# A change to a kernel

A Trainium2 kernel in Tile. Each change is traced through the code before it is run; then its result is given, and at the end why.

## The inputs

From the reference program:

~~~python
D_MODEL = 1024
BATCH = 1
SEQ = 256
DEPTH = 1
MEM_LEN = 256
DA_HEADS = 4
DA_HEAD_DIM = 64
DA_V_DIM = 2 * DA_HEAD_DIM
DA_QK_WIDTH = DA_HEADS * 2 * DA_HEAD_DIM
DA_WIDTH = DA_HEADS * DA_V_DIM
RW_HEADS = 4
RW_HEAD_DIM = 64
RW_WIDTH = RW_HEADS * RW_HEAD_DIM
RW_DECAY_LORA = 64
RW_AAA_LORA = 64
RW_GATE_LORA = 128
RW_COLS = 3 * RW_WIDTH + RW_DECAY_LORA + RW_AAA_LORA + RW_GATE_LORA
MEM_HEADS = 4
MEM_HEAD_DIM = 64
MEM_WIDTH = MEM_HEADS * MEM_HEAD_DIM
D_MIX = DA_WIDTH + RW_WIDTH + MEM_WIDTH
D_IN = 2 * DA_QK_WIDTH + DA_WIDTH + RW_COLS + MEM_WIDTH
Q_BLOCK = 128
N_GROUPS = 4
EXPERTS_PER_GROUP = 4
N_EXPERTS = N_GROUPS * EXPERTS_PER_GROUP
TOP_K_IN_GROUP = 2
D_EXPERT = 512
RMS_EPS = 1e-6
RW_GN_EPS = 64e-5
MASK_VALUE = -1e30
DEPTH_2 = 2
HEAD_DIM = 64
N_HEADS = D_MODEL // HEAD_DIM
A_HEADS = N_HEADS // 2
A_BRANCHES = ((128, 1), (512, 4), (2048, 16))
B_HEADS = N_HEADS - A_HEADS
B_Q_RANK = D_MODEL // 4
IDX_HEADS = 8
IDX_DIM = 32
TOPK_MAX = 256
def setup_inputs(seed=0):
    out = dict(first_inputs(seed))
    for name, value in second_inputs(seed + 1).items():
        if name != "x":
            out[name + "_2"] = value
    return out
def setup_inputs(seed=0):
    import zlib
    import numpy as np
    out = dict(_drawn_inputs(seed))
    spreads = {}
    factors = {'da_lambda_q2': 2.722,
     'da_lambda_k2': 22.514,
     'rw_w2': 22.561,
     'rw_k_k': 23.313,
     'rw_k_a': 3.92,
     'rw_gn_w': 18.435,
     'rw_gn_b': 29.231,
     'mem_norm': 7.357,
     'mem_q_norm': 7.652,
     'mem_k_norm': 8.0,
     'b_group_router': 15.965,
     'b_expert_router': 30.75,
     'final_g_2': 23.823,
     'hyb_cq_g_2': 49.007,
     'swa_sinks_2': 11.321,
     'da_q_norm': 8.0,
     'da_k_norm': 5.717,
     'da_lambda_q1': 46.376,
     'da_lambda_k1': 64.0,
     'da_subln': 6.274,
     'ffn_norm': 6.031,
     'norm_g_2': 2.695,
     'rel_bias_table_2': 3.867}
    for name, (base, spread) in spreads.items():
        noise = np.random.default_rng([zlib.crc32(name.encode()), seed]).standard_normal(out[name].shape)
        drawn = base * np.exp(spread * noise) if base else spread * noise
        out[name] = jnp.asarray(drawn.astype(out[name].dtype))
    for name, factor in factors.items():
        out[name] = (out[name] * factor).astype(out[name].dtype)
    return out
~~~

## The kernel

This version passes the check below. Parts that the changes do not touch are left out, as marked.

~~~python
import itertools
import math
from contextlib import ExitStack, contextmanager
import numpy as np
import concourse.bacc as _bacc
import concourse.bass as bass
import concourse.tile as _tile
from concourse import mybir
from concourse.bass_utils import run_bass_kernel_spmd as _run
F32 = mybir.dt.float32
F32R = mybir.dt.float32r
BF16 = mybir.dt.bfloat16
I32 = mybir.dt.int32
# ... lines 14 to 19 left out
T = 256
# ... lines 21 to 23 left out
class Net:
    def __init__(self, ctx, tc, I):
        self.ctx, self.tc, self.nc, self.I = ctx, tc, tc.nc, I
        nc = self.nc
        self.const = ctx.enter_context(tc.tile_pool(name="const", bufs=1))
        self.wk = ctx.enter_context(tc.tile_pool(name="wk", bufs=2))
        self.dram = ctx.enter_context(tc.tile_pool(name="dram", bufs=1, space=DRAM))
        self.raw0 = ctx.enter_context(tc.tile_pool(name="raw0", bufs=RAW))
# ... lines 32 to 38 left out
    def banks(self, **count):
        self.nbank = count
        with self.tc.tile_pool(name=self.nm("pp"), bufs=1, space=PSUM) as self.pp:
# ... lines 42 to 50 left out
    def setup(self):
        nc = self.nc
        self.ident = self.const.tile([128, 128], F32, name="ident")
# ... lines 54 to 56 left out
        self.mhalf = self.const.tile([128, 1], F32, name="mhalf")
        nc.gpsimd.memset(self.mhalf, -0.5)
        self.cols = self.const.tile([128, NCOL], F32, name="cols")
        nc.scalar.dma_start(self.cols, self.I["cols"])
# ... lines 61 to 66 left out
        r = next(self.ring).tile([128, 4096], F32, name=self.nm("raw"), tag="raw")
# ... lines 68 to 72 left out
        hi = self.wsp.tile([128, 1024], F32R, name=self.nm("wh"), tag="wh")
# ... lines 74 to 87 left out
    def prep(self, h, gain):
        nc = self.nc
        xh = self.wk.tile([128, 8, T], F32R, name=self.nm("xh"), tag="xh", bufs=1)
        xl = self.wk.tile([128, 8, T], F32R, name=self.nm("xl"), tag="xl", bufs=1)
        rs = []
        for t in range(2):
            for a in range(2):
# ... lines 95 to 102 left out
                dh = xh[:, a * 4:a * 4 + 4, t * 128:(t + 1) * 128]
                nc.scalar.copy(dh, xf)
                nc.vector.tensor_sub(xl[:, a * 4:a * 4 + 4, t * 128:(t + 1) * 128], xf, dh.bitcast(F32))
# ... lines 106 to 109 left out
        return xh, xl, rs
    def proj2(self, w, ncol, xh, xl, first):
# ... lines 112 to 115 left out
        def one(t, k):
# ... lines 117 to 119 left out
            self.mm3(out[t][:, :ncol], (xh[:, k, ts], xl[:, k, ts]), (hi[:, s], lo[:, s]), k == 0, k == 7)
# ... lines 121 to 134 left out
                pools += [st.enter_context(self.tc.tile_pool(name=self.nm("raw"), bufs=extra))] * extra
# ... lines 136 to 140 left out
    def phase(self):
        with self.tc.tile_pool(name=self.nm("ph"), bufs=2) as p:
            self.ph = p
# ... lines 144 to 146 left out
    def ffn(self, h, idx):
        nc = self.nc
        xh, xl, rs = self.prep(h, f"ffn_g{idx}")
        hh = self.ph.tile([128, 22, T], F32R, name=self.nm("hh"), tag="hh", bufs=1)
        hl = self.ph.tile([128, 22, T], F32R, name=self.nm("hl"), tag="hl", bufs=1)
        wsrc = self.I[f"ffn{idx}"]
        for j in range(6):
            n = 512 if j < 5 else 256
            if j < 5:
                wg = self.load(wsrc[2 * j])
                g = self.proj2(wg, 512, xh, xl, j == 0)
                wu = self.load(wsrc[2 * j + 1])
                u = self.proj2(wu, 512, xh, xl, j == 0)
            else:
                wgu = self.load(wsrc[10])
                g = self.proj2(wgu[:, :2048], 256, xh, xl, False)
                u = self.proj2(wgu[:, 2048:], 256, xh, xl, False)
            for t in range(2):
                s = self.ph.tile([128, 512], F32, name=self.nm("s"), tag="s")
                nc.scalar.activation(s[:, :n], g[t][:, :n], AF.Silu, scale=rs[t])
                m = self.ph.tile([128, 512], F32, name=self.nm("m"), tag="m")
# ... lines 168 to 173 left out
                nc.scalar.copy(dh, p3)
                nc.vector.tensor_sub(hl[:, 4 * j:4 * j + n // 128, t * 128:(t + 1) * 128], p3, dh.bitcast(F32))
        y = [[self.acc(), self.acc()] for _ in range(2)]
        hn = h
        for b in range(6):
            nk = 4 if b < 5 else 2
            wd = self.load(wsrc[11 + b][:, :nk * 1024])
            parts = [self.split(wd[:, i * 1024:(i + 1) * 1024]) for i in range(nk)]
            def one(t, i, a):
                k = 4 * b + i
                ts = slice(t * 128, (t + 1) * 128)
                s = slice(a * 512, (a + 1) * 512)
                self.mm3(y[t][a], (hh[:, k, ts], hl[:, k, ts]), (parts[i][0][:, s], parts[i][1][:, s]), k == 0, k == 21)
            if b < 5:
                for i in range(nk):
                    for t in range(2):
                        for a in range(2):
                            one(t, i, a)
            else:
                for t in range(2):
                    for a in range(2):
                        for i in range(nk):
                            one(t, i, a)
                        s = slice(a * 512, (a + 1) * 512)
# ... lines 198 to 211 stand in the diff
        src = bass.AP(v.tensor, v.offset + h0 * BL, [[1, 128], [BL, 4], [1, T]])
        self.nc.scalar.dma_start(b, src)
        return b
    def row_bc(self, cols):
        nc = self.nc
        ps = self.trp()
        for t in range(2):
            nc.tensor.transpose(ps[:, t * 128:(t + 1) * 128], cols[t].to_broadcast([128, 128]), self.ident)
        bc = self.wk.tile([128, T], F32, name=self.nm("bc"), tag="bc", bufs=2)
        nc.scalar.copy(bc, ps[:, :T])
        return bc
    def by_k(self, w, n, nk=8):
        kk = 1024 // n
        ps = [self.split(w[:, k * n:min(k + kk, nk) * n]) for k in range(0, nk, kk)]
        def get(k, c0, c1):
            hi, lo = ps[k // kk]
            s = slice((k % kk) * n + c0, (k % kk) * n + c1)
            return hi[:, s], lo[:, s]
        return get
    def by_col(self, w, c, nk=8):
        hi, lo = self.split(w[:, c * nk * 128:(c + 1) * nk * 128])
        def get(k, c0, c1):
            return hi[:, k * 128 + c0:k * 128 + c1], lo[:, k * 128 + c0:k * 128 + c1]
        return get
    def projT(self, get, xh, xl, nk=8, c0=0):
        ps = self.acc()
        for k in range(nk):
            self.mm3(ps[:, :T], get(k, c0, c0 + 128), (xh[:, k, :], xl[:, k, :]), k == 0, k == nk - 1)
        return ps
    def projN(self, get, c0, n, xh, xl):
        out = [self.acc(), self.acc()]
        for k in range(8):
            for t in range(2):
                ts = slice(t * 128, (t + 1) * 128)
                self.mm3(out[t][:, :n], (xh[:, k, ts], xl[:, k, ts]), get(k, c0, c0 + n), k == 0, k == 7)
        return out
    def attn_scores(self, qT, kT, biases, sink=None, raw=False):
        nc, wk = self.nc, self.ph
        out, dens = [], []
        for e in range(2):
            r = slice(64 * e, 64 * e + 64)
            ps = self.acc()
            nc.tensor.matmul(ps[:, 0:128], qT[r, 0:128], kT[r, 0:128], start=True, stop=True)
            nc.tensor.matmul(ps[:, 128:384], qT[r, 128:256], kT[r, :], start=True, stop=True)
# ... lines 256 to 274 left out
    def attn_out(self, s2, v, vcol, oh, ol, j):
        nc, wk = self.nc, self.ph
# ... lines 277 to 287 left out
        nc.scalar.copy(oh[:, j, :], po[:, :T])
        nc.vector.tensor_sub(ol[:, j, :], po[:, :T], oh[:, j, :].bitcast(F32))
# ... lines 290 to 296 left out
    def out_proj(self, wsrc, oh, ol, h):
# ... lines 298 to 300 left out
        for b in range(2):
            wd = self.load(wsrc[b])
            parts = [self.split(wd[:, i * 1024:(i + 1) * 1024]) for i in range(4)]
            def one(t, i, a):
# ... lines 305 to 307 left out
                self.mm3(y[t][a], (oh[:, k, ts], ol[:, k, ts]), (parts[i][0][:, s], parts[i][1][:, s]), k == 0, k == 7)
# ... lines 309 to 321 left out
    def o_tiles(self):
        return [self.ph.tile([128, 8, T], F32R, name=self.nm("o" + c), tag="o" + c, bufs=1) for c in "hl"]
    def evac_rows(self, ps, bc, scale, tag, bufs):
        x = self.ph.tile([128, T], F32, name=self.nm(tag), tag=tag, bufs=bufs)
        self.nc.vector.scalar_tensor_tensor(x, ps[:, :T], scale, bc, OP.mult, OP.mult)
# ... lines 327 to 329 left out
    def swa(self, h):
        nc = self.nc
        W = self.I["swa"]
        xh, xl, rs = self.prep(h, "swa_g")
        bc = self.row_bc(rs)
        w0 = self.load(W[0])
        kT = [self.evac_rows(self.projT(self.by_col(w0, i), xh, xl), bc, 1.0, "kT", 2) for i in range(2)]
        v = self.natural(self.projN(self.by_col(w0, 2), 0, 128, xh, xl), 128, rs, "vs")
        oh, ol = self.o_tiles()
        raws, bias = {}, {}
        def first(j):
# ... lines 341 to 343 left out
            if c == 0:
                raws[g] = self.load(W[1 + g])
            qT = self.evac_rows(self.projT(self.by_col(raws[g], c), xh, xl), bc, 0.125, "qT", 2)
            return self.attn_scores(qT, kT[g], [self.head_bias(bias[0], 2 * (j % 2) + e) for e in range(2)],
                                    self.col("sinks", 2 * j, 2))
        self.staggered(8, first, lambda j, s2: self.attn_out(s2, v, [64 * (j // 4)] * 2, oh, ol, j))
        return self.out_proj(W[3:5], oh, ol, h)
    def natural(self, ps, n, rs, tag):
        out = []
        for t in range(2):
            x = self.sb([n], tag) if tag in ("dq", "dk", "dv", "mq", "mkv") else self.ph.tile(
# ... lines 355 to 358 left out
    def hyb(self, h):
        nc, wk = self.nc, self.ph
        W = self.I["hyb"]
# ... lines 362 to 365 left out
        xh, xl, rs = self.prep(h, "hyb_g")
        bc = self.row_bc(rs)
        w0 = self.load(self.I["hyb_c"])
        cw = self.natural(self.projN(self.by_k(w0, 264), 0, 264, xh, xl), 264, rs, "cw")
        kiT = self.evac_rows(self.projT(self.by_col(w0[:, 8 * 264:], 0), xh, xl), bc, 1.0, "kiT", 1)
        wq = self.load(self.I["hyb_q"])
# ... lines 372 to 430 left out
        oh, ol = self.o_tiles()
        va = self.natural(self.projN(self.by_k(self.load(W[0]), 512), 0, 512, xh, xl), 512, rs, "va")
        raws, bias = {}, {}
        def first_a(j):
            if j % 2 == 0:
                raws[0] = self.load(W[1 + j // 2])
                bias[0] = self.load_bias(2 * j)
            c = 2 * (j % 2)
            qT = self.evac_rows(self.projT(self.by_col(raws[0], c), xh, xl), bc, 0.125, "qa", 2)
            kT = self.evac_rows(self.projT(self.by_col(raws[0], c + 1), xh, xl), bc, 1.0, "ka", 2)
            return self.attn_scores(qT, kT, [self.head_bias(bias[0], c + e) for e in range(2)])
        self.staggered(4, first_a, lambda j, s2: self.attn_out(s2, va, [128 * j, 128 * j + 64], oh, ol, j))
        vb = self.natural(self.projN(self.by_k(self.load(W[3]), 512), 0, 512, xh, xl), 512, rs, "va")
        def first_b(j):
            if j == 0:
                raws[0] = self.load(W[4])
            if j % 2 == 0:
                bias[0] = self.load_bias(8 + 2 * j)
            kT = self.evac_rows(self.projT(self.by_col(raws[0], j), xh, xl), bc, 1.0, "ka", 2)
            bb = []
            for e in range(2):
                t = wk.tile([128, 384], F32, name=self.nm("bb"), tag="bb", bufs=3)
                for (b, sl, _), hb in zip(blocks, self.head_bias(bias[0], 2 * (j % 2) + e)):
                    nc.gpsimd.tensor_tensor(t[:, sl], hb, madd[:, sl], OP.add)
                bb.append((t[:, :128], t[:, 128:]))
            return self.attn_scores(qb[j], kT, bb)
        self.staggered(4, first_b, lambda j, s2: self.attn_out(s2, vb, [128 * j, 128 * j + 64], oh, ol, 4 + j))
        return self.out_proj(W[5:7], oh, ol, h)
    def mixers(self, x):
        nc, wk = self.nc, self.ph
# ... lines 461 to 472 stand in the diff
        v = nat(2, "dv")
        qm = self.natural(self.projN(self.by_k(self.load(self.I["win_m"]), 256), 0, 256, xh, xl), 256, rs, "mq")
        m = next(self.ring).tile([128, 4096], F32, name=self.nm("mem"), tag="raw")
        mem = [m[:, :D], m[:, D:2 * D]]
        for t in range(2):
            nc.sync.dma_start(mem[t], self.I["mem"][t * 128:(t + 1) * 128])
        mh, ml, ms = self.prep(mem, "mem_g")
# ... lines 480 to 486 stand in the diff
            for t in range(2):
                nc.tensor.transpose(ps[:, j * 256 + t * 128:j * 256 + t * 128 + 128],
                                    Y[:, 4 * t + 2 * j:4 * t + 2 * j + 2, :], self.ident)
        p3 = ps.rearrange("p (j t) -> p j t", j=2)
        nc.scalar.copy(oh[:, 4:6, :], p3)
        nc.vector.tensor_sub(ol[:, 4:6, :], p3, oh[:, 4:6, :].bitcast(F32))
        return self.out_proj(self.I["wout"], oh, ol, x)
    def k1(self, name, i=0, n=None):
        o, w = COLS1[name]
        return self.c1[:, o + i:o + i + (w if n is None else n)]
    def sb(self, shape, tag, bufs=1, cls="a"):
        n = int(np.prod(shape))
        for size, count in CLASSES[cls]:
            if n <= size:
                t = self.ph.tile([128, size], F32, name=self.nm(tag), tag=f"{cls}{size}", bufs=count)[:, :n]
                if len(shape) == 2:
                    return t.rearrange("p (a b) -> p a b", a=shape[0])
                if len(shape) == 3:
                    return t.rearrange("p (a b c) -> p a b c", a=shape[0], b=shape[1])
                return t
    def rwkv_inputs(self, W, xh, xl, bc):
        nc = self.nc
        out = [self.sb([2, T], "mix", cls="r") for _ in range(4)]
        for i in range(8):
            if i % 4 == 0:
                raw = self.load(W[i // 4])
            ps = self.projT(self.by_col(raw, i % 4), xh, xl)
            cur = self.sb([T + 1], "cur", cls="r")
            nc.gpsimd.memset(cur[:, 0:1], 0.0)
            nc.vector.tensor_tensor(cur[:, 1:], ps[:, :T], bc, OP.mult)
            d = self.sb([T], "shd", cls="r")
            nc.vector.tensor_sub(d, cur[:, :T], cur[:, 1:])
            nc.vector.scalar_tensor_tensor(out[i // 2][:, i % 2, :], d, self.k1("mu", i, 1), cur[:, 1:],
                                           OP.mult, OP.add)
        return out
    def rwkv(self, rw):
        nc = self.nc
        sb = lambda shape, tag, bufs=1: self.sb(shape, tag, cls="r")
        mm, tr = nc.tensor.matmul, nc.tensor.transpose
        r, k, v = rw[0], rw[1], rw[2]
        xwa, xg = rw[3][:, 0, :], rw[3][:, 1, :]
        wa2, g2 = self.k1("wa2"), self.k1("g2")
# ... lines 529 to 532 left out
        nc.vector.tensor_scalar(half[:, 0:6], self.k1("wa0k"), 0.5, None, OP.mult)
# ... lines 534 to 536 left out
        for t in range(2):
            mm(gps[:, t * 256:t * 256 + 256], xg[:, t * 128:t * 128 + 128], g2, start=True, stop=True)
# ... lines 539 to 542 left out
        for hp in range(2):
            nc.vector.tensor_scalar(kk[:, hp, :], k[:, hp, :], self.k1("kk_g", hp, 1), None, OP.mult)
            nc.scalar.activation(sq[:, hp, :], kk[:, hp, :], AF.Square)
            for t in range(2):
                mm(ssp[:, t * 4 + hp * 2:t * 4 + hp * 2 + 2], sq[:, hp, t * 128:t * 128 + 128], self.k1("bsel"),
# ... lines 548 to 557 left out
        for hp in range(2):
            zp, ap = self.rkb(), self.rkb()
            mm(zp[:, :T], wa2[0:64, hp * 128:hp * 128 + 128], xwa[0:64], start=True, stop=True)
            mm(ap[:, :T], wa2[64:128, hp * 128:hp * 128 + 128], xwa[64:128], start=True, stop=True)
# ... lines 562 to 564 left out
            S, A, K = sg[:, hp, :], a[:, hp, :], kk[:, hp, :]
# ... lines 566 to 572 left out
            nc.vector.tensor_tensor_scan(wx.rearrange("p c t -> p (c t)"), dec.rearrange("p c t -> p (c t)"),
                                         self.k1("reset"), 0.0, OP.mult, OP.add)
# ... lines 575 to 577 left out
            nc.scalar.activation(A, ap[:, :T], AF.Tanh, bias=half[:, 2 + hp:3 + hp], scale=0.5)
            nc.vector.tensor_tensor(K, ip[:, :T], K, OP.mult)
            nc.vector.tensor_scalar(S, A, -1.0, half[:, 4 + hp:5 + hp], OP.add, OP.mult)
            nc.vector.tensor_scalar(A, A, -0.5, -0.5, OP.mult, OP.add)
# ... lines 582 to 584 left out
            nc.vector.tensor_tensor(A, A, K, OP.mult)
            nc.vector.tensor_tensor(c4(nb[:, hp, :]), c4(A), IW, OP.mult)
            nc.vector.tensor_tensor(c4(kt[:, hp, :]), c4(kn[:, hp, :]), IW, OP.mult)
            nc.vector.scalar_tensor_tensor(bo[:, hp, :], r[:, hp, :], self.k1("rk_g", hp, 1), kn[:, hp, :],
                                           OP.mult, OP.mult)
        tiles = lambda z: [z[:, 0, :], z[:, 1, :]]
# ... lines 591 to 593 left out
        for t in range(2):
            for hp in range(2):
                mm(bp[:, t * 4 + hp * 2:t * 4 + hp * 2 + 2], bon[hp][:, t * 128:t * 128 + 128], self.k1("bsel"),
# ... lines 597 to 599 left out
        maskkr = self.k1("maskkr").unsqueeze(1).to_broadcast([128, 4, 128])
# ... lines 601 to 613 left out
        m64 = lambda name, n=8: self.k1(name).unsqueeze(1).to_broadcast([128, n, 64])
# ... lines 615 to 632 left out
        def chunk_mm(ps, lhsT, rhs, n=64, more=None, half=None):
# ... lines 634 to 642 left out
        ps = self.rkb()
# ... lines 644 to 646 left out
        N0T, X, XT = sb([8, 64], "N0T"), sb([8, 64], "X"), sb([8, 64], "XT")
# ... lines 648 to 686 left out
        for par in range(2):
# ... lines 688 to 701 left out
            nc.vector.tensor_tensor(MT[:, par::2], pm.rearrange("p (t h) c -> p t h c", t=2),
                                    self.k1("eye").unsqueeze(1).unsqueeze(1).to_broadcast([128, 2, 2, 64]), OP.add)
# ... lines 704 to 708 left out
        ps = self.rkb()
        p3 = chunk_mm(ps, CR[:, :, 64:], Vn, more=(NR[:, :, 64:], Uv))
        Y = sb([8, 64], "Y")
        nc.scalar.copy(Y, p3)
        S = [None, DW[:, 0]]
# ... lines 714 to 724 left out
        for e in range(2):
# ... lines 726 to 732 left out
            yv = Y.rearrange("p (i e) c -> p i e c", e=2)
# ... lines 734 to 736 left out
        nc.vector.tensor_reduce(mean, Y, AX.X, OP.add)
        nc.vector.tensor_scalar(mean, mean, 1.0 / 64, None, OP.mult)
        b64 = lambda z: z.unsqueeze(2).to_broadcast([128, 8, 64])
        nc.vector.tensor_tensor(Y, Y, b64(mean), OP.subtract)
        sq = sb([8, 64], "Ysq")
        nc.scalar.activation(sq, Y, AF.Square, scale=0.125)
# ... lines 743 to 745 left out
        nc.vector.tensor_tensor(Y, Y, b64(var), OP.mult)
        row = lambda name: self.k1(name).rearrange("p (h c) -> p h c", h=4).unsqueeze(1).to_broadcast([128, 2, 4, 64])
        y4 = Y.rearrange("p (t h) c -> p t h c", t=2)
        nc.vector.tensor_tensor(y4, y4, row("gn_w"), OP.mult)
        nc.gpsimd.tensor_tensor(Vn, Vn, b64(bonus), OP.mult)
        nc.vector.tensor_tensor(y4, y4, row("gn_b"), OP.add)
        nc.vector.tensor_tensor(Y, Y, Vn, OP.add)
        nc.vector.tensor_tensor(Y, Y, g.rearrange("p t (h c) -> p (t h) c", h=4), OP.mult)
        return Y
    def head_norm(self, x, nh, out, eps=1e-6):
        nc = self.nc
        sq = self.sb([512], "hsq", 1)
        n = nh * 64
        nc.scalar.activation(sq[:, :n], x, AF.Square, scale=0.125)
        ss = self.sb([8], "hss", 2)
        v = lambda z: z.rearrange("p (h c) -> p h c", c=64)
        nc.vector.tensor_reduce(ss[:, :nh], v(sq[:, :n]), AX.X, OP.add)
        self.rstd(ss[:, :nh], eps, out=ss[:, :nh])
        nc.vector.tensor_tensor(v(out), v(x), ss[:, :nh].unsqueeze(2).to_broadcast([128, nh, 64]), OP.mult)
    def heads_T(self, xs, nj, gain, scale, tag):
        nc = self.nc
        out = self.sb([nj, T], tag, 1)
        for t in range(2):
            self.head_norm(xs[t], 2 * nj, xs[t])
            ps = self.trp()
            for j in range(nj):
                nc.tensor.transpose(ps[:, j * 128:j * 128 + 128], xs[t][:, j * 128:j * 128 + 128], self.ident)
            nc.vector.tensor_scalar(out[:, :, t * 128:t * 128 + 128],
# ... lines 774 to 781 stand in the diff
            nc.gpsimd.affine_select(dist[:, sl], dist[:, sl], pattern=[[-1, n]], compare_op=OP.is_ge, fill=1.0e33,
                                    base=128 * b, channel_multiplier=1)
# ... lines 784 to 790 stand in the diff
        nc.vector.tensor_tensor(nlam, ls[:, 1:2], ls[:, 0:1], OP.subtract)
        nc.vector.tensor_scalar(nlam, nlam, -(0.8 - 0.6 * math.exp(0.0)), None, OP.add)
        parts = ((0, slice(0, 128)), (1, slice(128, 384)))
        po = [None, None]
        def first(h):
            bias = sb([384], "dbias", 2)
            nc.vector.tensor_scalar(bias, dist, -(2.0 ** (-8.0 * (h + 1) / 4)), None, OP.mult)
            bb = (bias[:, 0:128], bias[:, 128:])
            s, den = self.attn_scores(qT[:, h], kT[:, h], [bb, bb], raw=True)
            nc.vector.tensor_scalar(den[1], den[1], nlam, None, OP.mult)
            for b, sl in parts:
                nc.vector.tensor_scalar(s[1][:, sl], s[1][:, sl], den[1][:, b:b + 1], None, OP.mult)
                nc.vector.scalar_tensor_tensor(s[0][:, sl], s[0][:, sl], den[0][:, b:b + 1], s[1][:, sl],
                                               OP.mult, OP.add)
            return s[0]
        def second(h, s):
            pt = self.trp()
            for i in range(3):
                nc.tensor.transpose(pt[:, i * 128:(i + 1) * 128], s[:, i * 128:(i + 1) * 128], self.ident)
            pT = sb([384], "pT", 2)
            nc.scalar.copy(pT, pt[:, :384])
            hs = slice(128 * h, 128 * h + 128)
            if h == 0:
                po[:] = [self.acc(), self.acc()]
            nc.tensor.matmul(po[0][:, hs], pT[:, 0:128], v[0][:, hs], start=True, stop=True)
            nc.tensor.matmul(po[1][:, hs], pT[:, 128:256], v[0][:, hs], start=True, stop=False)
            nc.tensor.matmul(po[1][:, hs], pT[:, 256:384], v[1][:, hs], start=False, stop=True)
        self.staggered(4, first, second)
        for t in range(2):
            o = sb([512], "do", 1)
# ... lines 821 to 832 left out
            nc.vector.tensor_scalar(xf, ps.rearrange("p (h t) -> p h t", h=4), self.k1("subln"),
                                    1.0 - (0.8 - 0.6 * math.exp(0.0)), OP.mult, OP.mult)
            ts = slice(t * 128, t * 128 + 128)
            nc.scalar.copy(oh[:, 0:4, ts], xf)
            nc.vector.tensor_sub(ol[:, 0:4, ts], xf, oh[:, 0:4, ts].bitcast(F32))
    def mem_attn(self, qm, mkv, oh, ol):
        nc, sb = self.nc, self.sb
        qT = self.heads_T(qm, 2, self.k1("memq_g"), 0.125, "mqT")
        kT = self.heads_T([m[:, :256] for m in mkv], 2, self.k1("memk_g"), 1.0, "mkT")
        def first(j):
            out = []
            for e in range(2):
# ... lines 845 to 848 left out
                for t in range(2):
                    sl = slice(t * 256, t * 256 + 256)
                    nc.tensor.matmul(ps[:, sl], qT[r, j, t * 128:t * 128 + 128], kT[r, j, :], start=True, stop=True)
# ... lines 852 to 854 left out
                    nc.scalar.activation(s[:, sl], ps[:, sl], AF.Exp, bias=nm[:, t:t + 1], accum_out=den[:, t:t + 1])
                nc.vector.reciprocal(den, den)
                for t in range(2):
                    sl = slice(t * 256, t * 256 + 256)
                    nc.vector.tensor_scalar(s[:, sl], s[:, sl], den[:, t:t + 1], None, OP.mult)
                out.append(s)
            return out
        def second(j, s2):
            po = self.acc()
            for e in range(2):
                r = slice(64 * e, 64 * e + 64)
                pt = self.trp()
                for kb in range(2):
                    for t in range(2):
                        nc.tensor.transpose(pt[:, kb * 256 + t * 128:kb * 256 + t * 128 + 128],
                                            s2[e][:, t * 256 + kb * 128:t * 256 + kb * 128 + 128], self.ident)
                pT = sb([512], "mpT", 2)
                nc.scalar.copy(pT, pt)
                c = 256 + 128 * j + 64 * e
                for kb in range(2):
                    nc.tensor.matmul(po[r, :T], mkv[kb][:, c:c + 64], pT[:, kb * 256:kb * 256 + 256],
                                     start=kb == 0, stop=kb == 1)
            nc.scalar.copy(oh[:, 6 + j, :], po[:, :T])
            nc.vector.tensor_sub(ol[:, 6 + j, :], po[:, :T], oh[:, 6 + j, :].bitcast(F32))
        self.staggered(2, first, second)
# ... lines 880 to 887 stand in the diff
                  for n in ("rh", "rl"))
        rw = ck("router").rearrange("p (k n) -> p k n", k=8)
        nc.scalar.copy(rh, rw)
        nc.gpsimd.tensor_tensor(rl, rw, rh.bitcast(F32), OP.subtract)
        xh, xl, rs = self.prep(h, "moe_g")
        L = st([2, 20], "L")
        ps = self.trp()
        for k in range(8):
            self.mm3(ps[:20, :T], (rh[:, k, :], rl[:, k, :]), (xh[:, k, :], xl[:, k, :]), k == 0, k == 7)
        lt = wk.tile([128, 512], F32, name="lt", tag="es", bufs=1)[:, :T]
        nc.scalar.copy(lt[:20], ps[:20, :T])
        ps = self.trp()
        for t in range(2):
            tr(ps[:, t * 32:t * 32 + 20], lt[:20, t * 128:(t + 1) * 128], self.ident[:20, :20])
            nc.vector.scalar_tensor_tensor(L[:, t, :], ps[:, t * 32:t * 32 + 20], rs[t], ck("rbias"), OP.mult, OP.add)
        nh = [wk.tile([128, D], F32R, name=self.nm("nh"), tag="nh", bufs=2) for _ in range(2)]
        nl = [wk.tile([128, D], F32R, name=self.nm("nl"), tag="nl", bufs=2) for _ in range(2)]
        self.moe_rows = (nh, nl)
        for t in range(2):
            for a in range(2):
                s = slice(a * 512, a * 512 + 512)
                xn = wk.tile([128, 512], F32, name=self.nm("xn"), tag="yf", bufs=2)
                nc.scalar.activation(xn, h[t][:, s], AF.Copy, scale=rs[t])
                nc.scalar.copy(nh[t][:, s], xn)
                nc.gpsimd.tensor_tensor(nl[t][:, s], xn, nh[t][:, s].bitcast(F32), OP.subtract)
        tt, red = nc.vector.tensor_tensor, nc.vector.tensor_reduce
        bc = lambda z, *s: z.to_broadcast([128] + list(s))
        key = ck("key4").unsqueeze(1)
        def first_max(x, tag):
            m, eq, km = st([2, 1], tag + "m"), st([2, 4], tag + "e"), st([2, 1], tag + "k")
            red(m, x, AX.X, OP.max)
            tt(eq, x, bc(m, 2, 4), OP.is_equal)
            tt(eq, eq, bc(key, 2, 4), OP.mult)
            red(km, eq, AX.X, OP.max)
            o = st([2, 4], tag + "o")
            tt(o, bc(key, 2, 4), bc(km, 2, 4), OP.is_equal)
# ... lines 924 to 927 left out
        tt(ge, gl, bc(gm, 2, 4), OP.subtract)
# ... lines 929 to 932 left out
        tt(el4, L[:, :, 4:20].rearrange("p t (g e) -> p t g e", g=4), bc(og.unsqueeze(3), 2, 4, 4), OP.mult)
# ... lines 934 to 941 left out
        ogb = bc(og.unsqueeze(3), 2, 4, 4)
        tt(Mk, bc(gm4.unsqueeze(2), 2, 4, 4), ogb, OP.mult)
        M2, G2 = Mk.rearrange("p t g e -> p t (g e)"), G.rearrange("p t g e -> p t (g e)")
        ps = self.trp()
# ... lines 946 to 948 left out
        pos = st([2, 16], "pos")
        p3 = ps[:, 0:32].rearrange("p (t e) -> p t e", t=2)
        nc.vector.scalar_tensor_tensor(pos, p3, 1.0, M2, OP.add, OP.mult)
        nc.vector.tensor_scalar(pos, pos, -1.0, None, OP.add)
        iota = ck("iota").unsqueeze(1)
        def places(q):
            P = wk.tile([128, 2, 256], F32R, name=self.nm("P"), tag="P", bufs=2)
            for t in range(2):
                tt(P[:, t, :].rearrange("p (e s) -> p e s", e=4), bc(pos[:, t, 4 * q:4 * q + 4].unsqueeze(2), 4, 64),
                   bc(iota, 4, 64), OP.is_equal)
            return P
        def gather(q, P):
            xe = self.wk.tile([128, 8, 256], F32, name=self.nm("xe"), tag="xh" if q % 2 == 0 else "xl", bufs=1)
            for k in range(0, 8, 2):
# ... lines 963 to 972 left out
                else:
                    nc.vector.tensor_tensor(xe[:, k:k + 2, :], ps.rearrange("p (k s) -> p k s", k=2),
                                            bc(self.col("moe_g", k, 2).unsqueeze(2), 2, 256), OP.mult)
# ... lines 976 to 986 left out
        tt(gw, o1, bc(w1, 2, 4), OP.mult)
        tt(o2, o2, bc(ex, 2, 4), OP.mult)
        tt(gw, gw, o2, OP.add)
        tt(G, bc(gw.unsqueeze(2), 2, 4, 4), ogb, OP.mult)
        over = wk.tile([128, 2, 16], F32, name="over", tag="over", bufs=1)
        nc.vector.scalar_tensor_tensor(over, pos, float(SLOTS), G2, OP.is_ge, OP.mult)
        big = st([2], "big")
        nc.vector.tensor_reduce(big[:, 0:1], pos.rearrange("p t e -> p (t e)"), AX.X, OP.max)
        tb = self.trp()
        tr(tb[:1, :128], big[:, 0:1], self.ident)
        flag = wk.tile([1, 2], I32, name="flag", tag="flag", bufs=1)
# ... lines 998 to 1001 left out
        W = self.I["moe"]
        y = [[self.acc(), self.acc()] for _ in range(2)]
        def first(p):
# ... lines 1005 to 1009 left out
            for b in range(4):
                w = self.load(W[6 * p + b])
# ... lines 1012 to 1043 left out
        def second(p, kept):
            hT, PT, gate = kept
            po = [self.trp(), self.trp()]
            for b in range(2):
                w = self.load(W[6 * p + 4 + b])
# ... lines 1049 to 1075 left out
    def moe_overflow(self, h):
# ... lines 1077 to 1080 left out
        with tc.If(n >= SLOTS):
            with tc.tile_pool(name="over", bufs=1) as p:
# ... lines 1083 to 1095 left out
                with tc.For_i(0, 8) as pair:
                    for e in range(2):
                        w = []
                        for b in range(6):
                            wj = p.tile([128, 2048], F32, name=f"ow{e}{b}", tag=f"ow{b}")
                            src = self.I["moe"][bass.ds(pair * 6 + b, 1)].rearrange("a p n -> (a p) n")
# ... lines 1102 to 1105 left out
                        for t in range(2):
# ... lines 1107 to 1114 left out
                            hd = p.tile([128, 512], F32, name=f"oh{e}{t}", tag="oh")
# ... lines 1116 to 1131 left out
                                                               OP.mult, OP.add)
    def final(self, h, out):
        nc, wk = self.nc, self.ph
        fg = wk.tile([128, D], F32, name="fg", bufs=1)
        nc.scalar.dma_start(fg, self.I["final_g"])
        for t in range(2):
            sq = wk.tile([128, D], F32, name=self.nm("fsq"), tag="fsq")
            ss = self.wk.tile([128, 1], F32, name=self.nm("ss"), tag="ss", bufs=4)
            nc.scalar.activation(sq, h[t], AF.Square, scale=1.0 / 32, accum_out=ss)
            r = self.rstd(ss, 1e-6)
            nc.vector.scalar_tensor_tensor(sq, h[t], r, fg, OP.mult, OP.mult)
            nc.sync.dma_start(out[t * 128:(t + 1) * 128], sq)
    def run(self, out):
        nc = self.nc
        h = self.new_h()
        for t in range(2):
            nc.sync.dma_start(h[t], self.I["x"][t * 128:(t + 1) * 128])
        with self.banks(acc=4, tr=2, rk=2), self.weights(0, 3), self.phase():
            h = self.mixers(h)
        with self.banks(acc=6, tr=2), self.phase():
            with self.weights(5, 0):
                h = self.moe(h)
            ahead = [self.load(self.I["ffn0"][i]) for i in range(RAW)]
            self.moe_overflow(h)
# ... lines 1156 to 1162 stand in the diff
            for i in (1, 2):
                with self.phase():
                    h = self.ffn(h, i)
            with self.phase():
                h = self.swa(h)
            with self.phase():
                h = self.ffn(h, 3)
            with self.phase():
                self.final(h, out)
SLOTS = 64
COLSM = {}
NCM = 0
for _n, _w in (("router", 160), ("rbias", 20), ("key4", 4), ("iota", 64), ("tri", 128), ("ones", 128)):
    COLSM[_n] = (NCM, _w)
    NCM += _w
COLS = {}
NCOL = 0
CLASSES = {"r": ((8, 8), (128, 2), (260, 4), (512, 14), (1024, 5)),
           "a": ((8, 12), (128, 1), (260, 2), (384, 3), (512, 9), (1024, 2))}
BL = 384
def _add(name, n):
    global NCOL
    COLS[name] = (NCOL, n)
    NCOL += n
for _i in range(4):
    _add(f"ffn_g{_i}", 8)
_add("hyb_g", 8)
_add("cq_g", 2)
for _n in ("attn_g", "mem_g", "moe_g"):
    _add(_n, 8)
_add("swa_g", 8)
_add("sinks", 16)
# ... lines 1195 to 1201 stand in the diff
    NC1 += _w
def _blk(w, c0, n):
    k = w.shape[0] // 128
    return w[:, c0:c0 + n].reshape(k, 128, n).transpose(1, 0, 2).reshape(128, k * n)
def _cols(*ws):
    return np.concatenate([_blk(w, c, 128) for w in ws for c in range(0, w.shape[1], 128)], 1)
def pack_ffn(w1, w3, w2):
    out = []
    for j in range(5):
        out.append(_blk(w1, 512 * j, 512))
        out.append(_blk(w3, 512 * j, 512))
    out.append(np.concatenate([_blk(w1, 2560, 256), _blk(w3, 2560, 256)], 1))
    for b in range(5):
        out.append(_blk(w2[512 * b:512 * b + 512], 0, 1024))
    last = _blk(w2[2560:], 0, 1024)
    out.append(np.concatenate([last, np.zeros_like(last)], 1))
    return np.ascontiguousarray(np.stack(out))
def bias_const():
    d = np.arange(BL) - 127
    df = np.maximum(d, 1).astype(np.float32)
    big = 16 + (np.log(df / np.float32(16)) / np.float32(math.log(128.0)) * np.float32(16)).astype(np.int32)
    bucket = np.where(d < 16, np.maximum(d, 0), np.minimum(big, 31))
    onehot = (bucket[None, :] == np.arange(32)[:, None]).astype(np.float32)
    c = (d <= 128).astype(np.int32) + (d % 4 == 0) + (d % 16 == 0)
    ok = d >= 0
    rows = np.empty((32, BL), np.float32)
    rows[:8] = np.where(ok & (c > 0), np.log(np.maximum(c, 1).astype(np.float32)), -1e30)
    rows[8:16] = np.where(ok, 0.0, -1e30)
    rows[16:] = np.where(ok & (d <= 127), 0.0, -1e30)
    return onehot, rows
def colvec(v):
    return np.asarray(v).reshape(-1, 128).T
def cols1(X):
    c = np.zeros((128, NC1), np.float32)
    def put(name, arr):
        o, n = COLS1[name]
        arr = np.asarray(arr)
        if arr.ndim == 1:
            arr = np.tile(arr[None], (128, 1))
        assert arr.shape == (128, n), (name, arr.shape)
        c[:, o:o + n] = arr
    f = lambda k: X[k][0]
    put("mu", colvec(f("rw_mu")))
    put("wa0k", np.concatenate([colvec(f("rw_w0")), colvec(f("rw_a0")), colvec(f("rw_k_a"))], 1))
    put("kk_g", colvec(f("rw_k_k")))
    put("rk_g", colvec(f("rw_r_k")))
    put("daq_g", colvec(f("da_q_norm")))
    put("dak_g", colvec(f("da_k_norm")))
    put("subln", colvec(f("da_subln")))
    put("memq_g", np.tile(f("mem_q_norm"), 2)[:, None])
# ... lines 1252 to 1258 stand in the diff
    m = np.arange(64)[None]
    q = p % 64
    one = lambda z: z.astype(np.float32)
    put("bsel", one(p // 64 == np.arange(2)[None]))
    put("maskkr", one(np.concatenate([q < m, q <= m], 1)))
    put("bd8", one(q // 8 == m // 8))
    put("low8", one((q // 8 == m // 8) & (m < q)))
    put("eye", one(q == m))
    for b in (16, 32, 64):
        put(f"off{b}", one((q // b == m // b) & (2 * q // b != 2 * m // b)))
    put("reset", one(np.arange(260) % 65 == 0))
    return c
def pack(X):
    X = {k: np.asarray(v) for k, v in X.items()}
    A = {}
    c = np.zeros((128, NCOL), np.float32)
    def put(name, arr):
        o, n = COLS[name]
        assert arr.shape[1] == n, (name, arr.shape)
        c[:arr.shape[0], o:o + n] = arr
    for i in range(4):
        l, s = divmod(i, 2)
        A[f"ffn{i}"] = pack_ffn(X["ffn_w1_2"][l, s], X["ffn_w3_2"][l, s], X["ffn_w2_2"][l, s])
        put(f"ffn_g{i}", colvec(X["norm_g_2"][l, 2 * s]))
    tab = X["rel_bias_table_2"]
    A["bconst"] = np.concatenate([*bias_const(), tab, tab], 1).astype(np.float32)
    w = X["swa_w_in_2"][0]
    k0, k1, vv = w[:, 1024:1088], w[:, 1088:1152], w[:, 1152:]
    b0 = np.concatenate([k0, k0, k1, k1, vv, np.zeros_like(vv)], 1)
    wo = X["swa_w_out_2"][0]
    A["swa"] = np.stack([_cols(b0), _cols(w[:, :512]), _cols(w[:, 512:1024]),
                         _blk(wo[:512], 0, 1024), _blk(wo[512:], 0, 1024)])
    put("swa_g", colvec(X["norm_g_2"][1, 1]))
    put("sinks", np.tile(X["swa_sinks_2"][0][None], (128, 1)))
    w = X["hyb_w_in_2"][0]
    qa, ka, va, cq, kb, vb, ki, wi = np.split(w, np.cumsum([512, 512, 512, 256, 512, 512, 32]), axis=1)
    wo = X["hyb_w_out_2"][0]
    A["hyb"] = np.stack([_blk(va, 0, 512),
                         *[_cols(qa[:, c:c + 128], ka[:, c:c + 128], qa[:, c + 128:c + 256], ka[:, c + 128:c + 256])
                           for c in (0, 256)],
                         _blk(vb, 0, 512), _cols(kb), _blk(wo[:512], 0, 1024), _blk(wo[512:], 0, 1024)])
    A["hyb_c"] = np.concatenate([_blk(np.concatenate([cq, wi], 1), 0, 264), _cols(np.concatenate([ki] * 4, 1))], 1)
    A["hyb_q"] = _blk(np.concatenate([X["hyb_wq_b_2"][0], X["hyb_wq_idx_2"][0]], 1), 0, 768)
    put("hyb_g", colvec(X["norm_g_2"][0, 1]))
    put("cq_g", colvec(X["hyb_cq_g_2"][0]))
    put("attn_g", colvec(X["attn_norm"][0]))
    put("mem_g", colvec(X["mem_norm"][0]))
    put("moe_g", colvec(X["ffn_norm"][0]))
    A["cols1"] = cols1(X)
    w = X["w_in"][0]
    A["win"] = np.stack([_cols(w[:, 1536:2048]), _cols(w[:, 2048:2560])] + [_blk(w, c, 512) for c in (0, 512, 1024)])
    A["win_m"] = _blk(w, 2560, 256)
    A["memkv"] = _blk(X["w_mem_kv"][0], 0, 512)
# ... lines 1312 to 1317 stand in the diff
    rb = np.concatenate([X["b_group_router"][0], X["b_expert_router"][0]])
    p = np.arange(128)
    for name, arr in (("router", _blk(rw, 0, 20)), ("rbias", np.tile(rb[None], (128, 1))),
                      ("key4", np.tile(np.float32([[4, 3, 2, 1]]), (128, 1))),
                      ("iota", np.tile(np.arange(64, dtype=np.float32)[None], (128, 1))),
                      ("tri", (p[:, None] < p[None]).astype(np.float32)), ("ones", np.ones((128, 128), np.float32))):
        o, n = COLSM[name]
        m[:, o:o + n] = arr
    A["colsm"] = m
    blocks = []
    for p in range(8):
        gu = [np.concatenate([X["w_e_gate"][0, e], X["w_e_up"][0, e]], 1) for e in (2 * p, 2 * p + 1)]
        dn = [X["w_e_down"][0, e] for e in (2 * p, 2 * p + 1)]
        for ws in (gu, dn):
            blocks += [np.concatenate([_blk(w[c:c + 256], 0, 1024) for w in ws], 1)
                       for c in range(0, ws[0].shape[0], 256)]
    A["moe"] = np.stack(blocks)
    A["final_g"] = np.tile(X["final_g_2"][None], (128, 1))
    A["x"] = X["x"][0]
    A["mem"] = X["mem"][0]
    A["cols"] = c
    return A
def kernel(**inputs):
    arrays = {k: np.ascontiguousarray(v) for k, v in pack(inputs).items()}
    nc = _bacc.Bacc("TRN2", target_bir_lowering=False, num_devices=1)
    I = {k: nc.dram_tensor(f"in_{k}", list(v.shape), mybir.dt.from_np(v.dtype), kind="ExternalInput").ap()
         for k, v in arrays.items()}
    out = nc.dram_tensor("out", [T, D], F32, kind="ExternalOutput").ap()
    with _tile.TileContext(nc, schedule_with_timeline_sim=True) as tc, ExitStack() as ctx:
        Net(ctx, tc, I).run(out)
    r = _run(nc, [{f"in_{k}": v for k, v in arrays.items()}], core_ids=[0])
    return r.results[0]["out"].reshape(1, T, D)
~~~

## The check

Each version is built for the chip and then run in the instruction-level simulator with its race detector on. The run must end, and the outputs must be finite and agree with the reference within bounds. A version can fail by a data race, a semaphore race, a deadlock, NaN or inf, wrong values, a read of memory that it has not written, or a refusal by the build. The simulator fills memory that was never written with NaN and refuses most reads of bytes that still belong to an earlier tile. Tile gives a tile its slot at its first write; tiles of one tag take their slots in the order in which the code first writes them, while other ready work may be reordered; a deadlock over slots is found when the kernel is built. The race detector takes semaphore waits and drains, with what follows from them, as order. Queue order serves between TensorE's matmuls and transposes, except in the row-tile case below; on another engine it does not order a compute instruction's write after an earlier compute instruction's read, whatever the distance. It also counts as data races, when nothing orders them, two engines on one PSUM bank and 32-partition quadrant, reads included; two matmuls from different row tiles of one tiling mode into one bank and quadrant; and two Pool instructions in which different Q7 cores both read or both write the same 16 partitions, the cores being counted from each operand's start partition. A wait on an engine's compute instruction covers its earlier compute instructions. Most reads of SBUF or PSUM bytes last written under another tensor's name are refused, padding included.

## Change 1, to the kernel above

~~~diff
--- before.py
+++ after.py
@@ -198,14 +198,15 @@
                         nc.vector.scalar_tensor_tensor(hn[t][:, s], y[t][a], 0.5, h[t][:, s], OP.mult, OP.add)
         return hn
     def bias_vectors(self):
-        nc, wk = self.nc, self.ph
-        oh = wk.tile([32, 3 * BL], F32, name="bias_const", bufs=1)
-        nc.scalar.dma_start(oh[:, :2 * BL + 32], self.I["bconst"])
+        nc = self.nc
+        oh = self.sb([1024], "bias_const")[:32, :2 * BL + 32]
+        nc.scalar.dma_start(oh, self.I["bconst"])
         ps = self.trp()
-        nc.tensor.matmul(ps[:32, :BL], oh[:, 2 * BL:2 * BL + 32], oh[:, :BL], start=True, stop=True)
-        nc.vector.tensor_add(oh[:, 2 * BL:], ps[:32, :BL], oh[:, BL:2 * BL])
+        nc.tensor.matmul(ps[:32, :BL], oh[:, 2 * BL:], oh[:, :BL], start=True, stop=True)
+        rows = oh[:, BL:2 * BL]
+        nc.vector.tensor_add(rows, ps[:32, :BL], rows)
         self.bvec = self.dram.tile([32, BL], F32, name="bvec")
-        nc.scalar.dma_start(self.bvec, oh[:, 2 * BL:])
+        nc.scalar.dma_start(self.bvec, rows)
     def load_bias(self, h0):
         b = self.ph.tile([128, 4, T], F32, name=self.nm("bias"), tag="bias", bufs=2)
         v = self.bvec
@@ -461,12 +462,14 @@
         c1 = wk.tile([128, NC1], F32, name="c1", tag="c1", bufs=1)
         nc.scalar.dma_start(c1, self.I["cols1"])
         self.c1 = c1
-        pos = wk.tile([128, 2 + T], I32, name="pos", tag="pos", bufs=1)
-        nc.scalar.dma_start(pos, self.I["pos"])
+        self.cm = self.const.tile([128, NCM], F32, name="cm")
         xh, xl, rs = self.prep(x, "attn_g")
         bc = self.row_bc(rs)
         W = self.I["win"]
-        Y = self.rwkv(self.rwkv_inputs(W, xh, xl, bc))
+        nc.scalar.dma_start(self.cm, self.I["colsm"])
+        rw = self.rwkv_inputs(W, xh, xl, bc)
+        self.bias_vectors()
+        Y = self.rwkv(rw)
         nat = lambda i, tag: self.natural(self.projN(self.by_k(self.load(W[2 + i]), 512), 0, 512, xh, xl), 512, rs, tag)
         qT = self.heads_T(nat(0, "dq"), 4, self.k1("daq_g"), 0.125, "dqT")
         kT = self.heads_T(nat(1, "dk"), 4, self.k1("dak_g"), 1.0, "dkT")
@@ -480,7 +483,7 @@
         mkv = self.natural(self.projN(self.by_k(self.load(self.I["memkv"]), 512), 0, 512, mh, ml), 512, ms, "mkv")
         oh = self.wk.tile([128, 8, T], F32R, name=self.nm("oh"), tag="xh", bufs=1)
         ol = self.wk.tile([128, 8, T], F32R, name=self.nm("ol"), tag="xl", bufs=1)
-        self.diff_attn(qT, kT, v, pos, oh, ol)
+        self.diff_attn(qT, kT, v, oh, ol)
         self.mem_attn(qm, mkv, oh, ol)
         ps = self.trp()
         for j in range(2):
@@ -774,8 +777,12 @@
                                     ps[:, :nj * 128].rearrange("p (j t) -> p j t", j=nj), gain, scale,
                                     OP.mult, OP.mult)
         return out
-    def diff_attn(self, qT, kT, v, pos, oh, ol):
+    def diff_attn(self, qT, kT, v, oh, ol):
         nc, sb = self.nc, self.sb
+        pos = sb([2 + T], "pos").bitcast(I32)
+        nc.scalar.dma_start(pos, self.I["pos"])
+        lam = sb([256], "lam")
+        nc.scalar.dma_start(lam, self.I["lam"])
         dist = sb([384], "dist")
         for b, sl, n in ((0, slice(0, 128), 128), (1, slice(128, 384), 256)):
             nc.vector.tensor_tensor(dist[:, sl], pos[:, b:b + 1].to_broadcast([128, n]), pos[:, 2:2 + n], OP.subtract)
@@ -784,7 +791,7 @@
         ls = sb([2], "ls")
         lj = sb([64], "lj")
         for i in range(2):
-            nc.vector.tensor_tensor_reduce(lj, self.k1("lam", 128 * i, 64), self.k1("lam", 128 * i + 64, 64), 1.0, 0.0,
+            nc.vector.tensor_tensor_reduce(lj, lam[:, 128 * i:128 * i + 64], lam[:, 128 * i + 64:128 * i + 128], 1.0, 0.0,
                                            OP.mult, OP.add, ls[:, i:i + 1])
         nc.scalar.activation(ls, ls, AF.Exp)
         nlam = sb([1], "nlam")
@@ -880,8 +887,7 @@
     def moe(self, h):
         nc, wk = self.nc, self.ph
         mm, tr = nc.tensor.matmul, nc.tensor.transpose
-        cm = wk.tile([128, NCM], F32, name="cm", tag="cm", bufs=1)
-        nc.scalar.dma_start(cm, self.I["colsm"])
+        cm = self.cm
         ck = lambda n: cm[:, COLSM[n][0]:COLSM[n][0] + COLSM[n][1]]
         st = lambda shape, tag: wk.tile([128] + shape, F32, name=self.nm(tag), tag=tag, bufs=1)
         rh, rl = (wk.tile([128, 512], F32R, name=n, tag="yr", bufs=4)[:, :160].rearrange("p (k n) -> p k n", k=8)
@@ -1156,7 +1162,6 @@
         self.ahead = ahead
         with self.banks(acc=6, tr=2), self.weights(1, 5):
             with self.phase():
-                self.bias_vectors()
                 h = self.ffn(h, 0)
             with self.phase():
                 h = self.hyb(h)
@@ -1195,7 +1200,7 @@
 COLS1 = {}
 NC1 = 0
 for _n, _w in (("mu", 8), ("wa0k", 6), ("kk_g", 2), ("rk_g", 2), ("daq_g", 1), ("dak_g", 1), ("subln", 1),
-               ("memq_g", 1), ("memk_g", 1), ("bsel", 2), ("wa2", 256), ("g2", 256), ("lam", 256), ("gn_w", 256),
+               ("memq_g", 1), ("memk_g", 1), ("bsel", 2), ("wa2", 256), ("g2", 256), ("gn_w", 256),
                ("gn_b", 256), ("maskkr", 128), ("low8", 64), ("bd8", 64), ("eye", 64), ("off16", 64), ("off32", 64),
                ("off64", 64), ("reset", 260)):
     COLS1[_n] = (NC1, _w)
@@ -1252,7 +1257,6 @@
     put("memk_g", np.tile(f("mem_k_norm"), 2)[:, None])
     put("wa2", np.concatenate([f("rw_w2"), f("rw_a2")], 0))
     put("g2", f("rw_g2"))
-    put("lam", np.concatenate([f("da_lambda_q1"), f("da_lambda_k1"), f("da_lambda_q2"), f("da_lambda_k2")]))
     put("gn_w", f("rw_gn_w"))
     put("gn_b", f("rw_gn_b"))
     p = np.arange(128)[:, None]
@@ -1312,6 +1316,8 @@
     wo = X["w_out"][0]
     A["wout"] = np.stack([_blk(wo[:512], 0, 1024), _blk(wo[512:], 0, 1024)])
     ps = X["positions"][0]
+    lam = np.concatenate([X[f"da_lambda_{n}"][0] for n in ("q1", "k1", "q2", "k2")])
+    A["lam"] = np.tile(lam[None], (128, 1))
     A["pos"] = np.concatenate([ps.reshape(2, 128).T, np.tile(ps[None], (128, 1))], 1).astype(np.int32)
     m = np.zeros((128, NCM), np.float32)
     rw = np.concatenate([X["w_group_router"][0], X["w_expert_router"][0]], 1)
~~~

### Trace

1. The hunks in order.
- `bias_vectors`: `oh` becomes a class "a" tile of tag `a1024` (count 2), viewed as `[:32, :800]`. The sum is written in place into `rows = oh[:, 384:768]` and stored to DRAM `bvec`. It uses one `trp()` bank.
- `mixers`: the `pos` load is removed. `self.cm` is made in `const` and loaded on the scalar queue. `bias_vectors()` runs between `rwkv_inputs` and `rwkv`, under `banks(acc=4, tr=2, rk=2)`.
- The `diff_attn` call loses `pos`.
- `diff_attn`: `pos` is `sb([258])` bitcast to I32, `lam` is `sb([256])`. Both are tag `a260` (count 2), loaded by scalar DMA.
- The reduce reads `lam` slices instead of `k1("lam")`.
- `moe`: `cm = self.cm`.
- `run`: `bias_vectors()` leaves the `ffn(h, 0)` phase.
- `COLS1` and `cols1` drop "lam", so `NC1` shrinks by 256.
- `pack` adds `A["lam"]`.

2. Shapes in `bias_vectors`. `bconst` is onehot (32×384), rows (32×384), then `tab, tab`. The old load filled `2*BL + 32` = 800 columns, so the table part is 32 wide. The new `oh` is [32, 800]. `oh[:, 2 * BL:]` is columns 768:800, the same 32 columns the old matmul took. The matmul has lhsT [32, 32], rhs [32, 384] and output `ps[:32, :384]`, 1536 bytes, inside one bank, with `start=True`. Every byte read lies in the 800 columns the DMA wrote.

3. In-place add. `tensor_add(rows, ps[:32, :BL], rows)` has one PSUM input, one SBUF input, and an output identical to the SBUF input, so no partial overlap arises. The matmul reads 0:384 and 768:800, not 384:768. The add depends on the matmul through `ps` and on the load through `rows`. The store reads `rows` after the add. The values equal the old `ps + oh[:, BL:2*BL]`.

4. Life of `bvec`. It sits in `self.dram`, entered on `ctx`, so it outlives the mixers phase. `load_bias` reads it in `hyb` and `swa` through a hand-built AP on `v.tensor`, the same tensor name. The write now comes two phases earlier, and the reading DMAs are issued from the scalar queue after much dependent work. Is the store's completion still waited on? The readers name the tile's tensor, and Tile records dependencies per tile access; the read lines are unchanged and only the distance grows. The furthest byte read is head 31: 31·384 + 127 + 255 = 12286, below 32·384 = 12288.

5. Tag `a1024`, two slots, first writes in code order: `bias_const` (new), `dqT` [4,256], `dkT` [4,256]. `dqT` takes the free slot. `dkT` needs the slot of `bias_const`, released after its matmul, add and store. Those depend on the `bconst` load and one `trp()` bank that precedes `rwkv`, on nothing later than `dkT`. No cycle forms. `mqT` and `mkT` are 512 elements and fall in `a512`. The `natural` tiles are declared with `[n]` ≤ 512. Other `a1024` users could only stand in omitted lines 821 to 832.

6. The `trp()` bank. The `tr` count is 2 in this phase. The previous printed user is `row_bc`, whose `ps` is released by `nc.scalar.copy(bc, ps[:, :T])`. The new `ps` is written by TensorE and read by VectorE alone, in dependency order. `trp` itself is left out.

7. Tag `a260`, two slots: who holds them when `pos` and `lam` arrive? `sb` takes the first size with `n <= size`. For class "a": 258 → 260 and 256 → 260. Now the earlier call: `qm = self.natural(..., 256, rs, "mq")`. In `natural`: `for t in range(2): x = self.sb([n], tag) if tag in ("dq", "dk", "dv", "mq", "mkv")`. With n = 256 and the default `cls="a"`, 256 exceeds 8 and 128 and fits 260. So `qm[0]` and `qm[1]` are both tag `a260`, and they fill both slots, which matches the count `(260, 2)` in `CLASSES`.

8. Order within `a260`: `qm[0]`, `qm[1]`, `pos`, `lam`. The last readers of `qm[t]` are in `mem_attn`: `heads_T(qm, 2, ...)` runs `head_norm(xs[t], 4, xs[t])` and two transposes per t. In code this comes after `diff_attn`. So `pos` waits for the release of `qm[0]` and `lam` for `qm[1]`. Is that a cycle, or can Tile hoist the `qm` readers ahead of `diff_attn`? They have no data dependence on `diff_attn`, so the slots of their own tiles decide.

9. The tiles those readers need. `head_norm` writes `sq = self.sb([512], "hsq")`, tag `a512`, and `ss = self.sb([8], "hss")`, tag `a8`. Tiles of one tag are first written in code order. In `a8` the order on the printed lines is: the `hss` tiles of `dq` and `dk`, then in `diff_attn` `ls = sb([2])` and `nlam = sb([1])`, then the `hss` of `qm[0]` and of `qm[1]`. The first write of `ls` is the changed reduce, with `ls[:, i:i + 1]` as accumulator output and `lam[:, 0:64]`, `lam[:, 64:128]` as inputs at i = 0.

10. The chain. The `lam` DMA needs an `a260` slot. As fourth tile of a two-slot tag, after `pos`, it needs both `qm` tiles released. Releasing `qm[0]` needs `tensor_tensor(v(out), v(x), ss...)`, which needs `tensor_reduce(ss[:, :nh], ...)`, the first write of an `a8` tile that follows `ls` in code. `ls` is first written by the reduce that reads `lam`. So `lam` waits on `qm`, `qm` waits on `hss`, `hss` waits on `ls`, `ls` waits on `lam`. The twelve slots of `a8` do not help, since the order binds and not the count.

11. A second loop through `a512`. `o = sb([512], "do", 1)` in `diff_attn` precedes the `hsq` for `qm[0]` in code. Its writer is in omitted lines 821 to 832, so this loop is noted but not relied on; step 10 stands on printed lines alone. In the old code `pos` had its own tag and `lam` lay in `c1`, so `diff_attn` took no `a260` slot in the printed lines.

12. Remaining places. `lam` slices: i = 0 reads 0:64 and 64:128, i = 1 reads 128:192 and 192:256, matching q1, k1, q2, k2. `pos` is [128, 258] int32 into an I32 view, no cast on the scalar queue. `cm` is 160+20+4+64+128+128 = 504 columns, 2016 bytes per partition held in `const` for the whole kernel. The mixers phase loses 1032 bytes of `pos` and 1024 of `c1`, a net fall of 40; `ffn(h, 0)` loses a 4608-byte tile; later phases gain 2016. The totals cannot be formed from the printed lines. `cm` is written once and read in `moe` under its own name.

13. Weighing. The slot cycle of step 10 holds on every schedule and is found when the kernel is built, before any simulation. A refusal for space from the 2016 bytes in `const` is possible but not shown. The forecast is a deadlock over the `a260` slots.

Verdict before the run: it deadlocks (chance of passing: 5 in 100).

### Result

The version deadlocked.

~~~text
DeadlockException: Deadlock detected!
Tile pos_263_1590 (needed by I-1591, InstDMACopy from kernel.py::783) is waiting for a slot of tag 'a260' of pool 'ph_5' (bufs=2); all of that tag's slots are held by mq_229_1459, mq_230_1461.
Tile raw_460_2342 (needed by I-2343, InstDMACopy from kernel.py::68) is waiting for a slot of tag 'raw' of pool 'raw0' (bufs=3); all of that tag's slots are held by raw_370_1948, raw_379_2014, raw_459_2332.
Tile wh_377_1962 (needed by I-1964, InstTensorCopy from kernel.py::75) is waiting for a slot of tag 'wh' of pool 'wsp_4' (bufs=3); all of that tag's slots are held by wh_371_1950, wh_373_1954, wh_375_1958.
If the tiles on a line above must be live at the same time, raise bufs= for their tag or give some of them another tag.
  line 1352, in kernel: with _tile.TileContext(nc, schedule_with_timeline_sim=True) as tc, ExitStack() as ctx:
~~~

## Trying a fix

Steps 7 to 10 found it: `pos_263_1590` wants an `a260` slot while `mq_229_1459` and `mq_230_1461` hold both. The `raw0` and `wsp_4` lines are likely followers. `pos` and `lam` need slots that wait on no later code; class "r" offers `r260` after `rwkv`.

~~~diff
--- before.py
+++ after.py
@@ -780,7 +780,7 @@
     def diff_attn(self, qT, kT, v, oh, ol):
         nc, sb = self.nc, self.sb
-        pos = sb([2 + T], "pos").bitcast(I32)
+        pos = sb([2 + T], "pos", cls="r").bitcast(I32)
         nc.scalar.dma_start(pos, self.I["pos"])
-        lam = sb([256], "lam")
+        lam = sb([256], "lam", cls="r")
         nc.scalar.dma_start(lam, self.I["lam"])
         dist = sb([384], "dist")
~~~

`r260` has four slots, and its printed users belong to `rwkv_inputs` and `rwkv`, before `diff_attn`. Their releases depend on no `qm` tile, so `lam`, `ls` and `hss` can proceed in order. The tag already exists, so this patch adds no space. Left-out users of `r260` are a small risk. The 2016 bytes of `cm` in `const` could still exceed later phases' space. Chance of passing: 85 in 100.

The patched version passed the check.

The run confirms that no slot deadlock remains and that `cm` in `const` fits; it was not made on a chip. The patch cures the fault for the check and keeps every hunk of the change; `pos` and `lam` now wait for releases of earlier `r260` tiles instead. The left-out users of that tag were guessed harmless, and the pass bears that out. Raising the count of `a260`, which the message offers as another way, was not tried, and no hunk ran alone.

## Why change 1 failed

The rule is Tile's, given with the check: tiles of one tag are first written in code order, so a tile that finds its slots full waits for readers, and those readers may need tiles that come later than its own consumers in another tag. Before the change `pos` had its own tag and `lam` lay in `c1`, so neither waited for a slot of `a260`.

On a chip. The build stops while the instructions are being ordered, so no program exists and nothing reaches a chip.

The trace in hindsight. Step 7 decided it by counting both `mq` tiles into `a260`; step 10 closed the cycle through `a8`. Three details are wrong, and none changes the verdict. Steps 8 and 10 overstate in making `lam` wait for both `mq` tiles: one release would do, since `pos` gives its slot back after the `dist` subtraction, but the cycle blocks even that one. Step 4 calls 12286 a byte; it is an element index. Step 5 names lines 821 to 832 as the only left-out place for another `a1024` user, but `mem_attn` also has left-out lines (845 to 848, 852 to 854) where `sb` is in scope.

Steps 5, 6 and 11 touched left-out lines and said so; step 11 was not relied on, and whether its `a512` loop binds was not run separately. The patched version keeps `cm` in `const` and the moved `bias_vectors`, which settles the space doubt of step 12 and, for the check, steps 4 and 5.

To carry over. When a tile is put into a shared tag, for instance by a size-class helper such as `sb`, work out its tag and list which tiles of that tag are still live at its first write. If they fill the slots and their readers come later in code, follow those readers' tiles tag by tag for a path back to the new tile.
